# A change to a kernel

A Trainium2 kernel in raw Bass. Each change is traced through the code before it is run; then its result is given, and at the end why.

## The inputs

From the reference program:

~~~python
D_MODEL = 1024
BATCH = 1
SEQ = 512
DEPTH = 2
DEC_BATCH = 8
DEC_SEQ = 1
PAST_LEN = 4096
PAGE_SIZE = 128
N_META = 16
CHUNK = 128
RET_HEADS = 4
RET_DK = 256
RET_DV = 512
RET_QK = RET_HEADS * RET_DK
RET_V = RET_HEADS * RET_DV
ROPE_BASE = 10000.0
RW_HEADS = 16
RW_N = 64
RW_C = RW_HEADS * RW_N
LORA_W = 64
LORA_A = 64
LORA_V = 32
LORA_G = 128
RWKV_IN = 3 * RW_C + LORA_W + LORA_A + LORA_G
C_IN = 2 * RET_QK + 2 * RET_V + RWKV_IN + 2 * D_MODEL
D_FF = ((8 * D_MODEL + 3 * 256 - 1) // (3 * 256)) * 256
NORM_EPS = 1e-6
LNX_EPS = 64e-5
kernel_name = 'retnet_rwkv7_parallel_hybrid_step'
_drawn_inputs = setup_inputs
def setup_inputs(seed: int = 0) -> dict:
    key = jax.random.key(seed)
    ks = jax.random.split(key, 32)
    f32 = jnp.float32
    def nrm(k, shape, scale):
        return jax.random.normal(k, shape, f32) * scale
    return {
        'x_prompt': nrm(ks[0], (BATCH, SEQ, D_MODEL), 1.0),
        'x_sample': nrm(ks[1], (DEC_BATCH, DEC_SEQ, D_MODEL), 1.0),
        'state_ret': nrm(ks[2], (DEPTH, DEC_BATCH, RET_HEADS, RET_DK, RET_DV), 0.3),
        'state_wkv': nrm(ks[3], (DEPTH, DEC_BATCH, RW_HEADS, RW_N, RW_N), 0.5),
        'state_shift': nrm(ks[4], (DEPTH, DEC_BATCH, RWKV_IN), 1.0),
        'meta_tokens': nrm(ks[5], (N_META, D_MODEL), 1.0),
        'norm_gain': 1.0 + nrm(ks[6], (DEPTH, 4, D_MODEL), 0.05),
        'w_in': nrm(ks[7], (DEPTH, D_MODEL, C_IN), D_MODEL ** -0.5),
        'w_ret_out': nrm(ks[8], (DEPTH, RET_V, D_MODEL), RET_V ** -0.5),
        'w_rwkv_out': nrm(ks[9], (DEPTH, RW_C, D_MODEL), RW_C ** -0.5),
        'w_out': nrm(ks[10], (DEPTH, D_MODEL, D_MODEL), D_MODEL ** -0.5),
        'rwkv_mu': jax.random.uniform(ks[11], (DEPTH, RWKV_IN), f32),
        'rwkv_w0': -2.0 + nrm(ks[12], (DEPTH, RW_C), 1.0),
        'rwkv_w2': nrm(ks[13], (DEPTH, LORA_W, RW_C), 0.5 * LORA_W ** -0.5),
        'rwkv_a0': nrm(ks[14], (DEPTH, RW_C), 0.1),
        'rwkv_a2': nrm(ks[15], (DEPTH, LORA_A, RW_C), 0.5 * LORA_A ** -0.5),
        'rwkv_g2': nrm(ks[16], (DEPTH, LORA_G, RW_C), LORA_G ** -0.5),
        'rwkv_kk': 0.85 + nrm(ks[17], (DEPTH, RW_C), 0.05),
        'rwkv_ka': 1.0 + nrm(ks[18], (DEPTH, RW_C), 0.05),
        'rwkv_rk': nrm(ks[19], (DEPTH, RW_C), 0.1),
        'rwkv_lnx_w': 1.0 + nrm(ks[20], (DEPTH, RW_C), 0.05),
        'rwkv_lnx_b': nrm(ks[21], (DEPTH, RW_C), 0.02),
        'rwkv_v0': 1.0 + nrm(ks[22], (DEPTH - 1, RW_C), 0.1),
        'rwkv_v1': nrm(ks[23], (DEPTH - 1, RW_C, LORA_V), RW_C ** -0.5),
        'rwkv_v2': nrm(ks[24], (DEPTH - 1, LORA_V, RW_C), 0.5 * LORA_V ** -0.5),
        'ffn_w1': nrm(ks[25], (DEPTH, D_MODEL, D_FF), D_MODEL ** -0.5),
        'ffn_w3': nrm(ks[26], (DEPTH, D_MODEL, D_FF), D_MODEL ** -0.5),
        'ffn_w2': nrm(ks[27], (DEPTH, D_FF, D_MODEL), D_FF ** -0.5),
    }
def setup_inputs(seed=0):
    import zlib
    import numpy as np
    out = dict(_drawn_inputs(seed))
    spreads = {}
    factors = {'rwkv_lnx_b': 3.514}
    for name, (base, spread) in spreads.items():
        noise = np.random.default_rng([zlib.crc32(name.encode()), seed]).standard_normal(out[name].shape)
        drawn = base * np.exp(spread * noise) if base else spread * noise
        out[name] = jnp.asarray(drawn.astype(out[name].dtype))
    for name, factor in factors.items():
        out[name] = (out[name] * factor).astype(out[name].dtype)
    return out
~~~

## The kernel

This version passes the check below. Parts that the changes do not touch are left out, as marked.

~~~python
import math
import numpy as np
import concourse.bass as bass
from concourse import mybir
F32 = mybir.dt.float32
F32R = mybir.dt.float32r
ALU = mybir.AluOpType
ACT = mybir.ActivationFunctionType
P = 128
DEPTH, D_MODEL, SEQ, N_META, NB = 2, 1024, 512, 16, 8
KT = D_MODEL // P
TP = SEQ + N_META
T = TP + NB
HALF = T // 2
NC = 5
L = 2 * math.ceil(TP / NC / 2)
CH = [(c * L, min(L, TP - c * L)) for c in range(NC)]
HB = TP // 2
RH, DK, DV = 4, 256, 512
WH, WN = 16, 64
FF = 2816
FK = FF // P
NRW = 26
LOAD = 8
GROUP = 4
NORM_EPS, LNX_EPS = 1e-6, 64e-5
LEVELS = (2, 4, 8, 16, 32, 64)
TAB = {}
# ... lines 29 to 33 left out
    TAB[_n] = (_at, _w)
    _at += _w
NTAB = _at
PAR = {}
# ... lines 38 to 42 left out
NPAR = _at
GAMMA = [1.0 - 2.0 ** (-5.0 - h) for h in range(RH)]
def stream_order():
    out = []
    def unit(m, kt, col):
        out.extend((m, k, col) for k in range(kt))
# ... lines 49 to 81 left out
NTILES = len(stream_order())
NLOADS = NTILES // LOAD
NGROUPS = NTILES // GROUP
assert NTILES % LOAD == 0 and NLOADS % 2 == 0
class Count:
    def __init__(self, known):
        self.known = known
        self.per = dict(known.get("per", {}))
        self.now, self.sems, self.new = {}, {}, {}
    def add(self, name, event, by=1):
        self.now[name] = self.now.get(name, 0) + by
        assert event not in self.new, event
        self.new[event] = (name, self.now[name])
        return self.sems[name], by
    def after(self, *event):
        name, value = self.known.get(event, (next(iter(self.sems)), 1))
        return self.sems[name], value
    def last(self, name):
        return self.sems[name], self.now[name]
    def result(self):
        return {**self.new, "per": dict(self.now)}
def program(nc, d, known):
    C = Count(known)
# ... lines 105 to 107 left out
    for e in ("pe", "vec", "act"):
        for p in phases:
            C.sems[f"{e}_{p}"] = nc.alloc_semaphore(f"{e}_{p}")
    QUEUED = ("par_in", "lora_in", "shift_in", "dec_in", "rst_in0", "rst_in1", "rst_in2", "rst_in3", "rst_out0",
              "rst_out1", "rst_out2", "rst_out3", "pst_out", "x_parked", "x_back", "y_parked", "y_back", "gate_out0", "gate_out1", "gate_in",
              "vf_out", "vf_in", "sh_out", "ws_in0", "ws_in1", "ws_out0", "ws_out1", "wp_out")
    for n in ("act_split", "pool_split", "pool_scan", "w_full0", "w_full1", *QUEUED):
        C.sems[n] = nc.alloc_semaphore(n)
    arrived = nc.alloc_semaphore("arrived")
    of_layer = [*C.sems.values(), arrived]
    table_in, x_in, y_out = (nc.alloc_semaphore(n) for n in ("table_in", "x_in", "y_out"))
    go = {n: nc.alloc_semaphore(f"go_{n}") for n in ("pe", "act", "vec", "sp")}
    def layer_end(eng, name):
        eng.drain().then_inc(arrived, 1)
        eng.wait_ge(go[name], 1)
        eng.sem_clear(go[name])
    place = {"next": (nc.sbuf_base + 31) // 32 * 32}
    def sb(name, w):
        at_ = place[name] = place["next"]
        place["next"] += (4 * w + 31) // 32 * 32
        return nc.alloc_sbuf_tensor_at(name, [P, w], F32, offset=at_)[:]
    def parts(name, w):
        return nc.alloc_sbuf_tensor_at(name + "_parts", [P, w], F32R, offset=place[name])[:]
# ... lines 131 to 142 left out
    tab = sb("tab", NTAB)
# ... lines 144 to 146 left out
    gd = sb("gd", T)
    rows = sb("rows", 3 * KT * NC + KT * NB)
    ps = nc.alloc_psum_tensor("ps", [P, 8, 512], F32)[:]
    def tb(name, rows_=P):
        a, w = TAB[name]
        return tab[0:rows_, a:a + w]
    def pr(name, i):
        a, _ = PAR[name]
        return par[:, a + i:a + i + 1]
    def cut(region, at, *shape, rows_=P):
        n = math.prod(shape)
        v = region[0:rows_, at:at + n]
        if len(shape) == 2:
            return v.rearrange("p (a b) -> p a b", a=shape[0])
        if len(shape) == 3:
            return v.rearrange("p (a b c) -> p a b c", a=shape[0], b=shape[1])
        return v
# ... lines 164 to 171 left out
    S_AT = [sum(TP - L * i for i in range(j)) for j in range(NC + 1)]
# ... lines 173 to 183 left out
    ks_tok = cut(yy_r, 6 * DV, DK)
    vs_tok = cut(yy_r, 6 * DV + DK, DV)
    QR = [slice(32 * i, 32 * i + NB) for i in range(4)]
# ... lines 187 to 198 left out
    toks = {}
    for n in ("Vt", "Bt", "Kt"):
        toks[n] = cut(xx, at, 4, P, rows_=L); at += 4 * P
# ... lines 202 to 204 left out
    c_tok = cut(xx, 0, 8, WN, rows_=L)
    u_tok = cut(xx, 8 * L, 8, WN, rows_=L)
    W1 = KT * WN
    ws = [cut(yy, i * W1, KT, WN) for i in range(2)]
# ... lines 209 to 224 left out
    gate_b = cut(arena, 1 * KT * T, KT, T)
    def slot(name):
        return slots.get(name, 0)
    def bank2(name, rows_=P, w=HALF):
        s = slot(name)
        return ps[0:rows_, 2 * s:2 * s + 2, 0:w]
    def wide(ap, w=HALF):
        return ap.rearrange("p (a b) -> p a b", b=w)
    def tensor_engine(pe):
        with pe.Fori(0, DEPTH) as l:
            state = {"tile": 0, "use": 0}
            order = []
            def take(name):
                n = state["use"]
                state["use"] += 1
                order.append(name)
                new_slots[name] = n % 4
                if n >= 4:
                    pe.wait_ge(*C.after("free", order[n - 4]))
                return n % 4
            def mm(phase, ins, *event):
                ins.then_inc(*C.add(f"pe_{phase}", event))
                C.new["tiles before", event] = state["tile"]
            def dense(phase, name, rhs, kt, ready=None):
                s = take(name)
                high, low_ = rhs
                for i in range(kt):
                    if ready:
                        pe.wait_ge(*C.after(*ready(i)))
                    t = state["tile"]
                    state["tile"] += 1
                    g = t // GROUP
                    if t % GROUP == 0:
                        pe.wait_ge(*C.after("w low", g))
                    cols = slice(t % GROUP * P, (t % GROUP + 1) * P)
                    wh, wl = w_parts[:, g % 3, 0, cols], w_parts[:, g % 3, 1, cols]
                    for m, (w, a) in enumerate(((wh, high), (wh, low_), (wl, high))):
                        for h in range(2):
                            ins = pe.matmul(ps[:, 2 * s + h, 0:HALF], w, a[:, i, h * HALF:(h + 1) * HALF],
                                            start=(i == 0 and m == 0), stop=(i == kt - 1 and m == 2))
                    if t % GROUP == GROUP - 1:
                        mm(phase, ins, "w used", g)
                if t % GROUP == GROUP - 1:
                    C.new["mm", name] = C.new["w used", g]
                    C.new["tiles before", ("mm", name)] = state["tile"]
                else:
                    mm(phase, ins, "mm", name)
            def small(phase, name, lhs, rhs, rows_=P):
                s = take(name)
                for i, (a, b) in enumerate(zip(lhs, rhs)):
                    for h in range(2):
                        ins = pe.matmul(ps[0:rows_, 2 * s + h, 0:HALF], a, b[:, h * HALF:(h + 1) * HALF],
                                        start=(i == 0), stop=(i == len(lhs) - 1))
                mm(phase, ins, "mm", name)
            def mean_of_sum(n):
                pe.wait_ge(*C.after("square sum", n, KT - 1))
                small("norm", (n,), [tb("mean_d")], [sq_at[n][:, 0, :]])
            def mean_square(n):
                s = take((n,))
                for i in range(KT):
                    pe.wait_ge(*C.after("squared", n, i))
                    for h in range(2):
                        ins = pe.matmul(ps[:, 2 * s + h, 0:HALF], tb("mean_d"), sq_at[n][:, i, h * HALF:(h + 1) * HALF],
                                        start=(i == 0), stop=(i == KT - 1))
                mm("norm", ins, "mm", (n,))
            pe.wait_ge(table_in, 16)
            mean_of_sum("n0")
            xp = split_xn["n0"]
            for h in range(RH):
                for n in ("q0", "q1", "k0", "k1", "v0", "v1", "v2", "v3", "g0"):
                    dense("ret", (n, h), xp, KT, (lambda i: ("normed", "n0", i)) if (n, h) == ("q0", 0) else None)
                pe.wait_ge(*C.after("v copied", h))
                for c2 in range((NC + 1) // 2):
                    s = take(("vt", h, c2))
                    for c in range(min(2, NC - 2 * c2)):
                        c0, n = CH[2 * c2 + c]
                        for i in range(4):
                            ins = pe.transpose(ps[0:n, 2 * s + c, i * P:(i + 1) * P], v[:, i, c0:c0 + n], tb("id"))
                    mm("ret", ins, "mm", ("vt", h, c2))
                pe.wait_ge(*C.after("k roped", h))
                for c4 in range(2):
                    s = take(("kt", h, c4))
                    for c in range(4 * c4, min(4 * c4 + 4, NC)):
                        for i in range(2):
                            a = (c % 2) * DK + i * P
                            c0, n = CH[c]
                            ins = pe.transpose(ps[0:n, 2 * s + (c % 4) // 2, a:a + P], k[:, i, c0:c0 + n], tb("id"))
                    mm("ret", ins, "mm", ("kt", h, c4))
                s = take(("kvs", h))
                for i in range(4):
                    pe.transpose(ps[0:NB, 2 * s, i * P:(i + 1) * P], v[:, i, TP:T], tb("id"))
                for i in range(2):
                    ins = pe.transpose(ps[0:NB, 2 * s + 1, i * P:(i + 1) * P], k[:, i, TP:T], tb("id"))
                mm("ret", ins, "mm", ("kvs", h))
                for j in range(NC):
                    s = take(("sc", h, j))
                    for half in range(2):
                        a, b = max(half * HB, j * L), (half + 1) * HB
                        if a >= b:
                            continue
                        for i in range(2):
                            ins = pe.matmul(ps[0:CH[j][1], 2 * s + half, a - half * HB:HB],
                                            k[:, i, j * L:j * L + CH[j][1]], q[:, i, a:b], start=(i == 0), stop=(i == 1))
                    mm("ret", ins, "mm", ("sc", h, j))
                def outer(b):
                    s = take(("so", h, b))
                    pe.wait_ge(*C.after("k masked", h, b))
                    for i in range(2):
                        ins = pe.matmul(ps[:, 2 * s + i, :], k_row[:, b % 2, i * P:(i + 1) * P], vs_tok,
                                        start=True, stop=True)
                    mm("ret", ins, "mm", ("so", h, b))
                def query(b):
                    s = new_slots["so", h, b]
                    pe.wait_ge(*C.after("state", h, b))
                    for i in range(4):
                        for j in range(2):
                            ins = pe.matmul(ps[:, 2 * s, i:i + 1], st[b % 4][:, j, i * P:(i + 1) * P],
                                            q[:, j, TP + b:TP + b + 1], start=(j == 0), stop=(j == 1))
                    mm("ret", ins, "sample out", h, b)
# ... lines 344 to 350 left out
                for i in range(4):
                    s = take(("pv", h, i))
                    for j in range(NC):
                        if i == 0:
# ... lines 355 to 364 left out
                    if i == 1:
                        query(6)
                        query(7)
                s = take(("st", h))
                pe.wait_ge(*C.after("k rows", h))
                for i in range(2):
# ... lines 371 to 375 left out
                pe.wait_ge(*C.after("o square sum", h, 3))
                small("ret", ("on", h), [tb("mean_v")], [o_sq[:, 0, :]])
            for b in range(KT // 2):
                dense("mix", ("gw", b), xp, KT)
# ... lines 380 to 393 left out
            def rest(b):
                dense("wkv", ("rw", b), xp, KT)
                if b == 0:
                    pe.wait_ge(*C.after("tanh"))
                small("wkv", ("w", b), [lora[:, b * P:(b + 1) * P]], [low[:, 0:T]])
                small("wkv", ("a", b), [lora[:, 1024 + b * P:1024 + (b + 1) * P]], [low[:, 0:T]])
            def v_gate(b):
                small("wkv", ("vm", b), [lora[:, 3072 + b * P:3072 + (b + 1) * P]], [low[:, T:2 * T]])
# ... lines 402 to 415 left out
            def sample_step(x_, b):
# ... lines 417 to 426 left out
                if x_ == 5:
                    s = take(("sy", b))
                    pe.wait_ge(*C.after("ws new", b))
                    for hp in range(KT):
                        for e in range(2):
                            lo = slice(e * WN, (e + 1) * WN)
                            ins = pe.matmul(ps[lo, 2 * s + e, hp:hp + 1], ws[b % 2][lo, hp, :],
                                            r_[lo, hp, TP + b:TP + b + 1], start=True, stop=True)
                    mm("scan", ins, "mm", ("sy", b))
            def grams(u, name, src, half, pairs):
                (c0, n), o = CH[u[0]], u[1]
                cs, hs = slice(c0, c0 + n), slice(half * WN, (half + 1) * WN)
                s = take((name, u, half, pairs[0]))
                rk = arena[hs, 0:6 * KT * T].rearrange("p (a k t) -> p a k t", a=6, t=T)
                for m, j in enumerate(pairs):
                    ins = pe.matmul(ps[0:n, 2 * s + m // 2, (m % 2) * 2 * n:(m % 2 + 1) * 2 * n],
                                    src[hs, 4 * o + j, cs], rk[:, 0:6:5, 4 * o + j, cs], start=True, stop=True)
                mm("scan", ins, "mm", (name, u, half, pairs[0]))
            def first_grams(u):
                if u[0] == 0:
                    pe.wait_ge(*C.after("scaled", 4 * u[1] + 3))
                grams(u, "B", a_, 0, (0, 1, 2, 3))
            first_grams((0, 0))
            for c, (c0, n) in enumerate(CH):
                cs = slice(c0, c0 + n)
                for o in range(2):
                    u = (c, o)
                    def token_rows(src, tok):
                        s = take((tok, u))
                        for j in range(4):
                            ins = pe.transpose(ps[0:n, 2 * s, j * P:(j + 1) * P], src[:, 4 * o + j, cs], tb("id"))
                        mm("scan", ins, "mm", (tok, u))
                    def four(name, lhs, rhs, half):
                        s = take((name, u, half))
                        for j in range(4):
                            i = 4 * half + j
                            ins = pe.matmul(ps[0:n, 2 * s, j * n:(j + 1) * n], mats[lhs][0:n, i, 0:n],
                                            mats[rhs][0:n, i, 0:n], start=True, stop=True)
                        mm("scan", ins, "mm", (name, u, half))
                    def turned(lv, half):
                        pe.wait_ge(*C.after("DT", u, half, lv))
                        s = take((f"D{lv}", u, half))
                        for j in range(4):
                            ins = pe.transpose(ps[0:n, 2 * s, j * n:(j + 1) * n], mats["DT"][0:n, 4 * half + j, 0:n],
                                               tab[0:n, TAB["id"][0]:TAB["id"][0] + n])
                        mm("scan", ins, "mm", (f"D{lv}", u, half))
                    token_rows(v_, "Vt")
                    grams(u, "B", a_, 1, (0, 1, 2, 3))
                    fill = [lambda: grams(u, "K", k_, 0, (0, 1)), lambda: grams(u, "K", k_, 0, (2, 3)),
                            lambda: grams(u, "K", k_, 1, (0, 1)), lambda: grams(u, "K", k_, 1, (2, 3)),
                            lambda: token_rows(a_, "Bt"), lambda: token_rows(k_, "Kt")]
                    for x_, lv in enumerate(LEVELS):
                        turned(lv, 0)
# ... lines 480 to 487 left out
                        if 2 * c + o < NB:
                            sample_step(x_, 2 * c + o)
                    s = take(("C", u))
                    pe.wait_ge(*C.after("s mid", u))
                    for j in range(4):
                        pe.matmul(ps[0:n, 2 * s, j * P:(j + 1) * P], kk_[:, 4 * o + j, cs],
                                  s_mid[:, j].rearrange("p a b -> p (a b)"), start=True, stop=False)
                        for e in range(2):
                            hs = slice(e * WN, (e + 1) * WN)
                            ins = pe.matmul(ps[0:n, 2 * s, j * P + e * WN:j * P + (e + 1) * WN],
                                            mats["Gak"][0:n, 4 * e + j, 0:n], toks["Vt"][0:n, j, hs],
                                            start=False, stop=(e == 1))
                    mm("scan", ins, "mm", ("C", u))
                    sy = take(("Y", u))
                    for j in range(4):
                        pe.matmul(ps[:, 2 * sy, j * n:(j + 1) * n], s_mid[:, j].rearrange("p a b -> p (a b)"),
                                  r_[:, 4 * o + j, cs], start=(j == 0), stop=False, skip_group_check=True)
                    def add_y(lhs, m, last):
                        for j in range(4):
                            for e in range(2):
                                hs = slice(e * WN, (e + 1) * WN)
                                ins = pe.matmul(ps[hs, 2 * sy, j * n:(j + 1) * n], lhs(j, e, hs),
                                                mats[m][0:n, 4 * e + j, 0:n], start=False,
                                                stop=(last and j == 3), skip_group_check=True)
                        return ins
                    add_y(lambda j, e, hs: toks["Vt"][0:n, j, hs], "Grk", False)
                    pe.wait_ge(*C.after("C done", u))
                    pe.wait_ge(*C.after("DT", u, 1, 128))
                    s = take(("U", u))
                    for j in range(4):
                        for e in range(2):
                            i = 2 * j + e
                            ins = pe.matmul(ps[0:n, 2 * s, i * WN:(i + 1) * WN], mats["DT"][0:n, 4 * e + j, 0:n],
                                            c_tok[0:n, i, :], start=True, stop=True)
                    mm("scan", ins, "mm", ("U", u))
                    pe.wait_ge(*C.after("U done", u))
                    s = take(("S", u))
                    for j in range(4):
                        dst = ps[:, 2 * s, j * P:(j + 1) * P]
                        pe.matmul(dst, toks["Kt"][0:n, j, :], toks["Vt"][0:n, j, :], start=True, stop=False)
                        ins = pe.matmul(dst, toks["Bt"][0:n, j, :],
                                        u_tok[0:n, 2 * j:2 * j + 2, :].rearrange("p a b -> p (a b)"), start=False, stop=True)
                    mm("scan", ins, "mm", ("S", u))
                    if u != (NC - 1, 1):
                        first_grams((c, 1) if o == 0 else (c + 1, 0))
                    ins = add_y(lambda j, e, hs: u_tok[0:n, 2 * j + e, :], "Grb", True)
                    mm("scan", ins, "mm", ("Y", u))
            pe.wait_ge(*C.after("Y done", (NC - 1, 1)))
            pe.wait_ge(*C.after("sy done", NB - 1))
            pe.wait_ge(*C.after("g low"))
            for b in range(-2, KT):
                if b + 2 < KT:
                    small("out", ("mu", b + 2), [tb("blk")], [r_[:, b + 2, :]])
                if 0 <= b + 1 < KT:
                    pe.wait_ge(*C.after("yc squared", b + 1))
                    small("out", ("va", b + 1), [tb("blk")], [k_[:, b + 1, :]])
                if b >= 0:
                    small("out", ("gg", b), [lora[:, 2048 + b * P:2048 + (b + 1) * P]], [low[:, T:2 * T]])
            for b in range(KT):
                dense("out", ("wo", b), split_r, KT, (lambda i: ("r low", i)) if b == 0 else None)
# ... lines 548 to 559 left out
    def scalar_engine(act):
        with act.Fori(0, DEPTH) as l:
            def do(phase, ins, *event):
                ins.then_inc(*C.add(f"act_{phase}", event))
                act.wait_ge(*C.last(f"act_{phase}"))
            groups = {"next": 0}
            def split_weights(name):
                until = min(known.get(("tiles before", ("mm", name)), 0) // GROUP + 3, NGROUPS)
                for g in range(groups["next"], until):
                    n = g * GROUP // LOAD
                    if g * GROUP % LOAD == 0:
                        act.wait_ge(C.sems[f"w_full{n % 2}"], 16 * (n // 2 + 1))
                    if g >= 3:
                        act.wait_ge(*C.after("w used", g - 3))
                    a = g * GROUP % LOAD * P
                    act.activation(w_parts[:, g % 3, 0, :], ring[:, n % 2, a:a + GROUP * P], ACT.Copy).then_inc(
                        *C.add("act_split", ("w high", g)))
                    groups["next"] = g + 1
            def got(name):
                split_weights(name)
                act.wait_ge(*C.after("mm", name))
            def square(n, src, i):
                do("norm", act.activation(sq_at[n][:, i, :], src[:, i, :], ACT.Square), "squared", n, i)
            def high(phase, dst, src, *event):
                do(phase, act.activation(dst, src, ACT.Copy), *event)
            def high_xn(n):
                for i in range(KT):
                    act.wait_ge(*C.after("raw", n, i))
                    high("norm", split_xn[n][0][:, i, :], ntmp[n][i % 2], "x high", n, i)
            def rsqrt(phase, buf, name, eps, scale=1.0):
                got(name)
                e = TAB["eps"][0] + eps
                do(phase, act.activation(wide(buf), bank2(name), ACT.Ln, bias=tab[:, e:e + 1], scale=scale), "free", name)
                do(phase, act.activation(buf, buf, ACT.Exp, scale=-0.5), "rsqrt", name)
            act.wait_ge(x_in, 16)
            for i in range(KT):
                square("n0", x, i)
            rsqrt("norm", rs_at["n0"], ("n0",), 0)
            high_xn("n0")
            for h in range(RH):
                for i in range(4):
                    got((f"v{i}", h))
                    if i == 0 and h:
                        act.wait_ge(*C.after("mm", ("on", h - 1)))
                    do("ret", act.activation(wide(v[:, i, :]), bank2((f"v{i}", h)), ACT.Copy),
                       *(("v copied", h) if i == 3 else ("v part", h, i)))
                    C.new["free", (f"v{i}", h)] = C.new["v copied", h] if i == 3 else C.new["v part", h, i]
                def gate(i):
                    got((f"g{i}", h))
                    if i == 0 and h:
                        act.wait_ge(*C.after("o gated", h - 1))
                    do("ret", act.activation(wide(g[:, i, :]), bank2((f"g{i}", h)), ACT.Sigmoid), "g sig", h, i)
                gate(0)
                for c2 in range((NC + 1) // 2):
                    got(("vt", h, c2))
                    s = slot(("vt", h, c2))
                    c, m = 2 * c2, min(2, NC - 2 * c2)
                    n = CH[c + m - 1][1]
                    do("ret", act.activation(v_tok[0:n, c:c + m, :], ps[0:n, 2 * s:2 * s + m, :], ACT.Copy),
                       "free", ("vt", h, c2))
                for c4 in range(2):
                    got(("kt", h, c4))
                    s = slot(("kt", h, c4))
                    cl = range(4 * c4, min(4 * c4 + 4, NC))
                    for c in cl:
                        a = (c % 2) * DK
                        kd = TAB["kdec"][0] + h * NC + c
                        n = CH[c][1]
                        do("ret", act.activation(k_tok[0:n, c, :], ps[0:n, 2 * s + (c % 4) // 2, a:a + DK], ACT.Copy,
                                                 scale=tab[0:n, kd:kd + 1]), "k row", h, c)
                    C.new["free", ("kt", h, c4)] = C.new["k row", h, cl[-1]]
                C.new["k rows", h] = C.new["k row", h, NC - 1]
                got(("kvs", h))
                s = slot(("kvs", h))
                if h == 0:
                    act.wait_ge(*C.after("ks zero"))
                for a in (0, 2):
                    high("ret", vs_tok[QR[a]], ps[0:NB, 2 * s, :], "v high row", h, a)
                for a in (0, 1):
                    high("ret", ks_tok[QR[a]], ps[0:NB, 2 * s + 1, 0:DK], "k high row", h, a)
                def sample_out(b):
                    act.wait_ge(*C.after("sample out", h, b))
                    s = slot(("so", h, b))
                    do("ret", act.activation(o_all[:, 4 * h:4 * h + 4, TP + b], ps[:, 2 * s, 0:4], ACT.Copy),
                       "free", ("so", h, b))
                def o_square(i):
                    do("ret", act.activation(o_sq[:, i, :], o_all[:, 4 * h + i, :], ACT.Square), "o squared", h, i)
                for i in range(1, 4):
                    gate(i)
                    sample_out(2 * i - 2)
                    sample_out(2 * i - 1)
                for i in range(4):
                    got(("pv", h, i))
                    do("ret", act.activation(wide(o_all[:, 4 * h + i, 0:TP], HB), bank2(("pv", h, i), P, HB), ACT.Copy),
                       "free", ("pv", h, i))
                    if i == 1:
                        sample_out(6)
                        sample_out(7)
# ... lines 658 to 666 left out
            def rwkv_gate(b):
                got(("gw", b))
                if b >= 2:
                    act.wait_ge(*C.after("gate out", b - 2))
                do("mix", act.activation(wide(gw_t[b % 2]), bank2(("gw", b)), ACT.Sigmoid), "free", ("gw", b))
            for b in range(KT // 2):
                for i in range(4 * b, 4 * b + 4):
                    high("mix", split_o[0][:, i, :], o_all[:, i, :], "o high", i)
                rwkv_gate(b)
            for b in range(KT):
# ... lines 677 to 685 left out
            act.wait_ge(*C.after("y parked"))
            do("wkv", act.activation(tmp[0][:, 0:1], tab[:, TAB["id"][0]:TAB["id"][0] + 1], ACT.Copy, scale=0.0), "z0")
            do("wkv", act.activation(tmp[1][:, 0:1], tab[:, TAB["id"][0]:TAB["id"][0] + 1], ACT.Copy, scale=0.0), "z1")
            seen = []
            def raw(i):
                n = len(seen)
                seen.append(i)
                got(("rw", i))
                if n >= 2:
                    act.wait_ge(*C.after("shifted", seen[n - 2]))
                do("wkv", act.activation(wide(tmp[n % 2][:, 1:T + 1]), bank2(("rw", i)), ACT.Copy), "free", ("rw", i))
                do("wkv", act.activation(sh_new[:, i, :], tmp[n % 2][:, TP:T + 1], ACT.Copy), "shift kept", i)
# ... lines 698 to 704 left out
            got("v1")
            act.wait_ge(*C.after("low zero"))
            do("wkv", act.activation(wide(low[0:32, T:2 * T]), bank2("v1", 32), ACT.Copy), "v low")
            C.new["free", "v1"] = C.new["v low",]
            for b in range(KT):
# ... lines 710 to 727 left out
                if b == KT - 1:
                    do("wkv", act.activation(low[:, T:2 * T], gd, ACT.Sigmoid), "g low")
                split_weights(("kn", b))
                act.wait_ge(*C.after("floor", b))
# ... lines 732 to 744 left out
                    def token_rows(tok):
                        got((tok, u))
                        s = slot((tok, u))
                        do("scan", act.activation(toks[tok][0:n].rearrange("p a b -> p (a b)"), ps[0:n, 2 * s, :], ACT.Copy),
                           "free", (tok, u))
# ... lines 750 to 781 left out
            def yc_square(b):
                act.wait_ge(*C.after("yc", b))
                do("out", act.activation(k_[:, b, :], r_[:, b, :], ACT.Square), "yc squared", b)
            def high_r(b):
                act.wait_ge(*C.after("y gated", b))
                high("out", split_r[0][:, b, :], r_[:, b, :], "r high", b)
# ... lines 788 to 809 left out
            def high_h(b):
                act.wait_ge(*C.after("hidden", b))
                high("ffn", split_h[0][:, b, :], gtmp[b % 3], "hidden high", b)
# ... lines 813 to 829 left out
    def vector_engine(vec):
        with vec.Fori(0, DEPTH) as l:
            def do(phase, ins, *event):
                ins.then_inc(*C.add(f"vec_{phase}", event))
                vec.wait_ge(*C.last(f"vec_{phase}"))
            def got(name):
                vec.wait_ge(*C.after("mm", name))
            def mul(phase, out, a, b, *event):
                do(phase, vec.tensor_tensor(out, a, b, ALU.mult), *event)
            def low_part(phase, split, i, src, *event):
                do(phase, vec.tensor_tensor(split[1][:, i, :], src, split[0][:, i, :].bitcast(F32), ALU.subtract), *event)
            def sum_squares(n):
                vec.wait_ge(*C.after("squared", n, 0))
                for i in range(1, KT):
                    vec.wait_ge(*C.after("squared", n, i))
                    do("norm", vec.tensor_tensor(sq_at[n][:, 0, :], sq_at[n][:, 0, :], sq_at[n][:, i, :], ALU.add),
                       "square sum", n, i)
            def norm_add(n, src, gain):
                vec.wait_ge(*C.after("rsqrt", (n,)))
                for i in range(KT):
                    do("norm", vec.scalar_tensor_tensor(ntmp[n][0], src[:, i, :], pr("gain", gain * KT + i), rs_at[n],
                                                        ALU.mult, ALU.mult), "scaled part", n, i)
                    do("norm", vec.tensor_tensor(x[:, i, :], x[:, i, :], ntmp[n][0], ALU.add), "added", n, i)
            def norm_split(n, gain):
                def low_xn(i):
                    vec.wait_ge(*C.after("x high", n, i))
                    if n == "n0" and i == 0:
                        vec.wait_ge(*C.after("x parked"))
                    low_part("norm", split_xn[n], i, ntmp[n][i % 2], "normed", n, i)
# ... lines 859 to 864 left out
                low_xn(KT - 1)
            vec.wait_ge(table_in, 16)
            zeros = tab[:, 0:2 * DK]
            do("ret", vec.tensor_scalar(k_row, zeros.rearrange("p (a b) -> p a b", a=2), 0.0, None, ALU.mult), "k row zero")
            do("ret", vec.tensor_scalar(vs_tok, zeros, 0.0, None, ALU.mult), "vs zero")
            do("ret", vec.tensor_scalar(ks_tok, tab[:, 0:DK], 0.0, None, ALU.mult), "ks zero")
# ... lines 871 to 874 left out
            for h in range(RH):
# ... lines 876 to 881 left out
                        do("ret", vec.scalar_tensor_tensor(ra, m, sc, cos, ALU.mult, ALU.mult), "ra", t, h, i)
                        do("ret", vec.scalar_tensor_tensor(rb, n, sc, sin, ALU.mult, ALU.mult), "rb", t, h, i)
                        if i == 1:
                            C.new["free", (t + "0", h)] = C.new["free", (t + "1", h)] = C.new["rb", t, h, i]
                        do("ret", vec.tensor_tensor(dst[:, i, :], rope_a, rope_b, op),
                           *((t + " roped", h) if i else ("half roped", t, h)))
                def gate(i):
                    vec.wait_ge(*C.after("g sig", h, i))
                    mul("ret", wide(g[:, i, :]), bank2((f"g{i}", h)), wide(g[:, i, :]), "free", (f"g{i}", h))
                gate(0)
                vec.wait_ge(*C.after("k high row", h, 1))
                s = slot(("kvs", h))
                for a in (1, 3):
                    do("ret", vec.tensor_tensor(vs_tok[QR[a]], ps[0:NB, 2 * s, :], vs_tok[QR[0]].bitcast(F32), ALU.subtract),
                       "v low row", h, a)
                for a in (2, 3):
                    do("ret", vec.tensor_tensor(ks_tok[QR[a]], ps[0:NB, 2 * s + 1, 0:DK], ks_tok[QR[0]].bitcast(F32),
                                                ALU.subtract), "k low row", h, a)
                C.new["free", ("kvs", h)] = C.new["k low row", h, 3]
                def mask(b):
                    if b >= 2:
                        got(("so", h, b - 2))
                    r8 = TAB["row8"][0] + b
                    do("ret", vec.tensor_scalar(k_row[0:ROWS4, b % 2, :], ks_tok[0:ROWS4].bitcast(F32),
                                                tab[0:ROWS4, r8:r8 + 1], None, ALU.mult),
                       "k masked", h, b)
# ... lines 908 to 918 left out
                        do("ret", vec.tensor_tensor(sT[j][0:n, a - j * L:b - j * L], ps[0:n, 2 * s + half, a - half * HB:HB],
                                                    dec[0:n, a - j * L:b - j * L], ALU.mult),
                           *(("scores", h, j) if half else ("first scores", h, j)))
# ... lines 922 to 928 left out
                        do("ret", vec.scalar_tensor_tensor(st[b % 4], st[b % 4], GAMMA[h],
                                                           bank2(("so", h, b), P, 512), ALU.mult, ALU.add), "state", h, b)
# ... lines 931 to 935 left out
                    do("ret", vec.tensor_tensor(o_sq[:, 0, :], o_sq[:, 0, :], o_sq[:, i, :], ALU.add), "o square sum", h, i)
# ... lines 937 to 941 left out
            for i in range(16):
                vec.wait_ge(*C.after("o high", i))
                low_part("mix", split_o, i, o_all[:, i, :], "o low", i)
            vec.wait_ge(*C.after("pst out", RH - 1))
# ... lines 946 to 952 left out
            vec.wait_ge(*C.after("shift in"))
            def shift(i, dst):
                n = len(seen)
                seen.append(i)
                vec.wait_ge(*C.after("free", ("rw", i)))
                rw = tmp[n % 2]
                do("wkv", vec.tensor_tensor(tmp[2][:, 0:TP], rw[:, 0:TP], rw[:, 1:TP + 1], ALU.subtract), "diff", i)
                do("wkv", vec.tensor_tensor(tmp[2][:, TP:T], sh_in[:, i, :], rw[:, TP + 1:T + 1], ALU.subtract), "diff s", i)
                do("wkv", vec.scalar_tensor_tensor(dst, tmp[2][:, 0:T], pr("mu", i), rw[:, 1:T + 1], ALU.mult, ALU.add),
                   "shifted", i)
# ... lines 963 to 966 left out
            EM = math.exp(-0.5)
# ... lines 968 to 1038 left out
                    def m4(m, half):
                        return mats[m][0:n, 4 * half:4 * half + 4, 0:n]
                    def b4(name, half):
                        return ps[0:n, 2 * slot((name, u, half)), 0:4 * n].rearrange("p (a b) -> p a b", b=n)
                    def mask_(m, k=4):
                        return bcm(tb(m, n)[:, 0:n], k)
                    def gram_masks(name, half, pairs, m, which):
                        key = (name, u, half, pairs[0])
                        got(key)
                        s = slot(key)
                        for bk in range(len(pairs) // 2):
                            src = ps[0:n, 2 * s + bk, 0:4 * n].rearrange("p (a t b) -> p a t b", a=2, t=2)[:, :, which, :]
                            j = 4 * half + pairs[0] + 2 * bk
                            do("scan", vec.tensor_tensor(mats[m][0:n, j:j + 2, 0:n], src,
                                                         mask_(("incl_st", "strict_st")[which], 2), ALU.mult),
                               m, u, half, pairs[0] + 2 * bk)
                            C.new["free", key] = C.new[m, u, half, pairs[0] + 2 * bk]
# ... lines 1056 to 1093 left out
            def centre(b):
                got(("mu", b))
                do("out", vec.scalar_tensor_tensor(wide(r_[:, b, :]), bank2(("mu", b)), -1.0 / WN, wide(r_[:, b, :]),
                                                   ALU.mult, ALU.add), "yc", b)
                C.new["free", ("mu", b)] = C.new["yc", b]
            def low_r(b):
                vec.wait_ge(*C.after("r high", b))
                low_part("out", split_r, b, r_[:, b, :], "r low", b)
            def low_y(b):
                vec.wait_ge(*C.after("y high", b))
                low_part("out", split_y, b, y[:, b, :], "y low", b)
            centre(0)
# ... lines 1106 to 1132 left out
            def low_h(b):
                vec.wait_ge(*C.after("hidden high", b))
                low_part("ffn", split_h, b, gtmp[b % 3], "hidden low", b)
            for b in range(FK):
# ... lines 1137 to 1147 left out
    def bc(ap, n):
        return ap.unsqueeze(len(ap.shape)).broadcast_to([*ap.shape, n])
    def bcm(ap, n):
        return ap.unsqueeze(1).broadcast_to([ap.shape[0], n, ap.shape[1]])
    def sync_engine(sp):
        sp.dma_start(xx[:, 0:KT * T], d["x"]).then_inc(x_in, 16)
        sp.dma_start(tab, d["tab"]).then_inc(table_in, 16)
        with sp.Fori(0, DEPTH) as l:
            def dma(name, out, in_, *event):
                sp.dma_start(out, in_).then_inc(*C.add(name, event, 16))
# ... lines 1158 to 1161 left out
            def load_state(h, b):
                dma(f"rst_in{b % 4}", st[b % 4], d["sret"][bass.ds(l, 1), b, h].rearrange("a (t p) v -> p (a t) v", p=P),
                    "rst in", h, b)
# ... lines 1165 to 1187 left out
            def gate_out(b):
                sp.wait_ge(*C.after("free", ("gw", b)))
                dma(f"gate_out{b % 2}", d["gate"][:, b, :], gw_t[b % 2], "gate out", b)
# ... lines 1191 to 1205 left out
            def load_ws(b):
                dma(f"ws_in{b % 2}", ws[b % 2], d["swkv"][bass.ds(l, 1), b].rearrange("a p k v -> p (a k) v"), "ws in", b)
# ... lines 1208 to 1233 left out
    def pool_engine(pool):
        with pool.Fori(0, DEPTH) as l:
            def load(n):
                if n >= 2:
                    pool.wait_ge(*C.after("w low", (n - 1) * LOAD // GROUP - 1))
                pool.dma_start(ring[:, n % 2], d["w"][bass.ds(l * NLOADS + n, 1)].rearrange("a p n -> p (a n)")).then_inc(
                    C.sems[f"w_full{n % 2}"], 16)
# ... lines 1241 to 1244 left out
                def do(out, a_op, b_op, op, *event):
                    pool.tensor_tensor(out, a_op, b_op, op).then_inc(*C.add("pool_scan", event))
                    pool.wait_ge(*C.last("pool_scan"))
# ... lines 1248 to 1257 left out
            for g in range(NGROUPS):
# ... lines 1259 to 1266 left out
                a = g * GROUP % LOAD * P
                pool.wait_ge(*C.after("w high", g))
                pool.tensor_tensor(w_parts[:, g % 3, 1, :], ring[:, n % 2, a:a + GROUP * P], w_parts[:, g % 3, 0, :].bitcast(F32),
                                   ALU.subtract).then_inc(*C.add("pool_split", ("w low", g)))
# ... lines 1271 to 1287 left out
    def put(name, a):
        o, w = TAB[name]
        t[:a.shape[0], o:o + w] = a
# ... lines 1291 to 1301 left out
    def level(n):
        return ((a // (2 * n) == b // (2 * n)) & (a // n > b // n)) * 1.0
# ... lines 1304 to 1319 left out
def kernel(**inputs):
    import concourse.bacc as bacc
    from concourse.bass_utils import run_bass_kernel_spmd
    I = {n: np.asarray(a) for n, a in inputs.items()}
    f = np.float32
    def blocks(a):
        a = np.swapaxes(a, -1, -2)
        a = a.reshape(*a.shape[:-2], -1, P, a.shape[-1])
        return np.ascontiguousarray(np.swapaxes(a, -3, -2))
    def unblocks(a):
        a = np.swapaxes(a, -3, -2)
        a = a.reshape(*a.shape[:-3], -1, a.shape[-1])
        return np.ascontiguousarray(np.swapaxes(a, -1, -2))
# ... lines 1333 to 1338 left out
    def col(a):
        return np.swapaxes(a.reshape(DEPTH, -1, P), 1, 2)
    def twice(a):
        return np.concatenate([a[:1], a])
# ... lines 1343 to 1353 left out
    tab, dec = tables()
# ... lines 1355 to 1360 left out
    def build(known):
        nc = bacc.Bacc("TRN2", target_bir_lowering=False, num_devices=1)
        d = {n: nc.dram_tensor(f"in_{n}", list(a.shape), F32, kind="ExternalInput").ap() for n, a in arrays.items()}
        d |= {n: nc.dram_tensor(f"out_{n}", list(s), F32, kind="ExternalOutput").ap() for n, s in outs.items()}
        d |= {n: nc.dram_tensor(f"tmp_{n}", list(s), F32, kind="Internal").ap() for n, s in scratch.items()}
        return nc, program(nc, d, known)
# ... lines 1367 to 1370 left out
    got = {n: np.asarray(r[f"out_{n}"]) for n in outs}
    y = unblocks(got["y"].reshape(P, KT, T))
    def heads(a):
        a = a.reshape(*a.shape[:-3], 2, WN, KT, WN)
        n = a.ndim
        return np.ascontiguousarray(np.moveaxis(a, [n - 2, n - 4, n - 1, n - 3], [n - 4, n - 3, n - 2, n - 1])
                                    .reshape(*a.shape[:-4], WH, WN, WN))
# ... lines 1378 to 1381 left out
~~~

## The check

Each version is built for the chip and then run in the instruction-level simulator with its race detector on. The run must end, and the outputs must be finite and agree with the reference within bounds. A version can fail by a data race, a semaphore race, a deadlock, NaN or inf, wrong values, a read of memory that it has not written, or a refusal by the build. The simulator fills memory that was never written with NaN and refuses most reads of bytes that still belong to an earlier tile.

## Change 1, to the kernel above

~~~diff
--- before.py
+++ after.py
@@ -294,6 +294,13 @@
                 for n in ("q0", "q1", "k0", "k1", "v0", "v1", "v2", "v3", "g0"):
                     dense("ret", (n, h), xp, KT, (lambda i: ("normed", "n0", i)) if (n, h) == ("q0", 0) else None)
                 pe.wait_ge(*C.after("v copied", h))
+                pe.wait_ge(*C.after("k roped", h))
+                s = take(("kvs", h))
+                for i in range(4):
+                    pe.transpose(ps[0:NB, 2 * s, i * P:(i + 1) * P], v[:, i, TP:T], tb("id"))
+                for i in range(2):
+                    ins = pe.transpose(ps[0:NB, 2 * s + 1, i * P:(i + 1) * P], k[:, i, TP:T], tb("id"))
+                mm("ret", ins, "mm", ("kvs", h))
                 for c2 in range((NC + 1) // 2):
                     s = take(("vt", h, c2))
                     for c in range(min(2, NC - 2 * c2)):
@@ -301,7 +308,6 @@
                         for i in range(4):
                             ins = pe.transpose(ps[0:n, 2 * s + c, i * P:(i + 1) * P], v[:, i, c0:c0 + n], tb("id"))
                     mm("ret", ins, "mm", ("vt", h, c2))
-                pe.wait_ge(*C.after("k roped", h))
                 for c4 in range(2):
                     s = take(("kt", h, c4))
                     for c in range(4 * c4, min(4 * c4 + 4, NC)):
@@ -310,12 +316,6 @@
                             c0, n = CH[c]
                             ins = pe.transpose(ps[0:n, 2 * s + (c % 4) // 2, a:a + P], k[:, i, c0:c0 + n], tb("id"))
                     mm("ret", ins, "mm", ("kt", h, c4))
-                s = take(("kvs", h))
-                for i in range(4):
-                    pe.transpose(ps[0:NB, 2 * s, i * P:(i + 1) * P], v[:, i, TP:T], tb("id"))
-                for i in range(2):
-                    ins = pe.transpose(ps[0:NB, 2 * s + 1, i * P:(i + 1) * P], k[:, i, TP:T], tb("id"))
-                mm("ret", ins, "mm", ("kvs", h))
                 for j in range(NC):
                     s = take(("sc", h, j))
                     for half in range(2):
@@ -520,13 +520,15 @@
                             ins = pe.matmul(ps[0:n, 2 * s, i * WN:(i + 1) * WN], mats["DT"][0:n, 4 * e + j, 0:n],
                                             c_tok[0:n, i, :], start=True, stop=True)
                     mm("scan", ins, "mm", ("U", u))
-                    pe.wait_ge(*C.after("U done", u))
                     s = take(("S", u))
                     for j in range(4):
-                        dst = ps[:, 2 * s, j * P:(j + 1) * P]
-                        pe.matmul(dst, toks["Kt"][0:n, j, :], toks["Vt"][0:n, j, :], start=True, stop=False)
-                        ins = pe.matmul(dst, toks["Bt"][0:n, j, :],
-                                        u_tok[0:n, 2 * j:2 * j + 2, :].rearrange("p a b -> p (a b)"), start=False, stop=True)
+                        pe.matmul(ps[:, 2 * s, j * P:(j + 1) * P], toks["Kt"][0:n, j, :], toks["Vt"][0:n, j, :],
+                                  start=(j == 0), stop=False, skip_group_check=True)
+                    pe.wait_ge(*C.after("U done", u))
+                    for j in range(4):
+                        ins = pe.matmul(ps[:, 2 * s, j * P:(j + 1) * P], toks["Bt"][0:n, j, :],
+                                        u_tok[0:n, 2 * j:2 * j + 2, :].rearrange("p a b -> p (a b)"), start=False,
+                                        stop=(j == 3), skip_group_check=True)
                     mm("scan", ins, "mm", ("S", u))
                     if u != (NC - 1, 1):
                         first_grams((c, 1) if o == 0 else (c + 1, 0))
@@ -587,8 +589,9 @@
                     act.wait_ge(*C.after("raw", n, i))
                     high("norm", split_xn[n][0][:, i, :], ntmp[n][i % 2], "x high", n, i)
             def rsqrt(phase, buf, name, eps, scale=1.0):
+                e = TAB["eps"][0] + eps
+                do(phase, act.activation(gd[:, 0:1], tab[:, e:e + 1], ACT.Ln), "table", name)
                 got(name)
-                e = TAB["eps"][0] + eps
                 do(phase, act.activation(wide(buf), bank2(name), ACT.Ln, bias=tab[:, e:e + 1], scale=scale), "free", name)
                 do(phase, act.activation(buf, buf, ACT.Exp, scale=-0.5), "rsqrt", name)
             act.wait_ge(x_in, 16)
@@ -610,6 +613,14 @@
                         act.wait_ge(*C.after("o gated", h - 1))
                     do("ret", act.activation(wide(g[:, i, :]), bank2((f"g{i}", h)), ACT.Sigmoid), "g sig", h, i)
                 gate(0)
+                got(("kvs", h))
+                s = slot(("kvs", h))
+                if h == 0:
+                    act.wait_ge(*C.after("ks zero"))
+                for a in (0, 2):
+                    high("ret", vs_tok[QR[a]], ps[0:NB, 2 * s, :], "v high row", h, a)
+                for a in (0, 1):
+                    high("ret", ks_tok[QR[a]], ps[0:NB, 2 * s + 1, 0:DK], "k high row", h, a)
                 for c2 in range((NC + 1) // 2):
                     got(("vt", h, c2))
                     s = slot(("vt", h, c2))
@@ -629,14 +640,6 @@
                                                  scale=tab[0:n, kd:kd + 1]), "k row", h, c)
                     C.new["free", ("kt", h, c4)] = C.new["k row", h, cl[-1]]
                 C.new["k rows", h] = C.new["k row", h, NC - 1]
-                got(("kvs", h))
-                s = slot(("kvs", h))
-                if h == 0:
-                    act.wait_ge(*C.after("ks zero"))
-                for a in (0, 2):
-                    high("ret", vs_tok[QR[a]], ps[0:NB, 2 * s, :], "v high row", h, a)
-                for a in (0, 1):
-                    high("ret", ks_tok[QR[a]], ps[0:NB, 2 * s + 1, 0:DK], "k high row", h, a)
                 def sample_out(b):
                     act.wait_ge(*C.after("sample out", h, b))
                     s = slot(("so", h, b))
~~~

### Trace

1. Hunks in order.
 - PE, head loop: the `("kvs", h)` take and its six transposes move ahead of the `vt` and `kt` takes, and the `k roped` wait moves with them. This touches PSUM slots, `v` and `k`.
 - PE, scan: the `("S", u)` group splits into four Kt·Vt matmuls before the `U done` wait and four Bt·u matmuls after it. Flags become `start=(j == 0)` and `stop=(j == 3)`.
 - ACT, `rsqrt`: a new one-column Ln reads `tab[:, e:e + 1]` and writes `gd[:, 0:1]` before `got(name)`.
 - ACT, head loop: the high-row copies into `vs_tok` and `ks_tok` move ahead of the `vt` and `kt` copies.

2. Slots in head 0. Takes q0, q1, k0, k1, v0..v3, g0 are 0..8. Now kvs=9 (slot 1), vt0..2=10..12, kt0=13 (slot 1), kt1=14, sc0=15.
 - kvs waits for v1 free, vt2 for g0 free, kt0 for kvs free, sc1 for vt2 free.
 - Can kt0 starve? `free kvs` is VectorE's `k low row h 3`. It needs `gate(0)` and ACT's `k high row h 1`, and both now come before ACT's `vt` waits.
 - ACT's `got(("kvs", h))` needs PE past `k roped`, which comes from VectorE's ropes ahead of its own `gate(0)`.
 - No cycle appears, and the number of takes is unchanged.

3. Does any reader of `vs_tok` or `ks_tok` lose protection? Head h-1's last `outer` reads `vs_tok` before PE issues head h's v0, and ACT has waited for that matmul. The last `mask` precedes that outer through `k masked`. The `ks zero` wait moved with the block. In head h, `outer` waits for `k masked`, which VectorE issues after both low-row loops. `v_tok` is covered by sc1's wait for vt2 free, before `pv`. These moves hold.

4. S group bits. j=0 starts, with all 128 output partitions written, so the bank's bits clear in all four quadrants. j=1..3 then find clear bits and overwrite disjoint columns, and the Bt matmuls find set bits and add. This is the Trainium skill's PSUM rule on `has_written`: one `first_mm` in the bank, disjoint columns afterwards. Y and U hold other slots, and no other start enters the S bank in between.

5. Is Kt in SBUF before the early matmul, now that `U done` comes later? Kt's transpose take comes from the `fill` list; the lines that call it are left out. If it runs inside the level loop, C, Y, U and S are four further takes. So the take at Kt+4 is at or before S, and has waited for `("free", ("Kt", u))`, which is ACT's copy. Vt is read by C already. `u_tok` is still behind `U done`. The next unit's Vt copy needs a PE event after S. The S take waits for an item before C, just as it did, so no cycle is added.

6. The `rsqrt` write. `gd` has its own `sb` allocation. Its printed read is the `g low` sigmoid, on the same engine with a completion wait. Other uses may be in left-out lines and are not judged. The event `("table", name)` is distinct per name. The output is one F32 SBUF column, legal for ScalarE.

7. The `rsqrt` read. Who orders `tab` for ACT at the first call? `tab` is written by `sp.dma_start(tab, d["tab"]).then_inc(table_in, 16)`. ACT's first trip is `act.wait_ge(x_in, 16)`, eight `square("n0", x, i)`, then `rsqrt("norm", rs_at["n0"], ("n0",), 0)`. The squares read `x` only, and each waits only for its own `act_norm` count, 1 to 8.
 - Before the change, `got(("n0",))` came first. It waits for `pe_norm`, and PE raises that only after `pe.wait_ge(table_in, 16)`, so `tab` was ordered through PE.
 - Now `act.activation(gd[:, 0:1], tab[:, e:e + 1], ACT.Ln)` runs before that `got`. The only DMA semaphore ACT has seen is `x_in`.

8. Could `x_in` imply that the table landed? Both DMAs are issued by `sp`, x first and tab second. The Trainium skill's DMA page says two DMAs through the same engine are not ordered, and that only the full semaphore count shows that a DMA's data has landed. Here the order is even the wrong way round: the first DMA's count says nothing of the second. Eight squares give time, not order.

9. Does another path exist? `split_weights` with its `w_full` waits is inside `got`, after the new read. VectorE and PE wait for `table_in`, but ACT waits for neither of them before the Ln. The printed start of `scalar_engine` has no `table_in` wait. The DMA write of `tab` and ScalarE's read of its eps column are unordered in layer 0. Later calls follow the first `got`, so they are ordered.

10. Weighing. The kvs move and the S split close. The warm-up Ln reads `tab` with no ordering against its DMA, on every schedule, at the start of the kernel. Its result is discarded, so values would survive, and if the DMA is late the read could meet unwritten bytes. The missing ordering does not depend on timing, so the forecast is a data race on `tab`.

Verdict before the run: it fails with a data race (chance of passing: 5 in 100).

### Result

The version failed with a data race.

~~~text
RaceCondition: Single-core race (core 0)
READ(tab_58) without proper synchronization with prior op WRITE(tab_58) that updates table_in to 16, but this READ only waited on table_in >= 0. The prior op is SDMA packets on HWDGE queue of SP (qSPDynamicHW) engines 0,1,2,3,4,5,6,7,8,9,10,11,12,13,14,15 (#1 on engine 0).
Prior Instruction I-22860 :  SP DMACopy out=[dt.float32@tab_58_set:[[3162, 128], [1, 3162]]] in=[dt.float32@in_tab_set:[[3162, 128], [1, 3162]]] queue=qSPDynamicHW mode=Copy oob_is_err=True cce_op=AluOpType.bypass single_packet=False ant_dge_precooked=True  update:S[table_in]+=16
Current Instruction I-14199 : ACT Activation wait:S[act_norm]>=8 out=[dt.float32@gd_62_set:[[536, 128], [1, 1]]] in=[dt.float32@tab_58_set+576:[[3162, 128], [1, 1]], 0, 1, 0] func=ActivationFunctionType.Ln  update:S[act_norm]++1
~~~

## Trying a fix

Steps 7 to 9 found this fault. Activation I-14199, the new Ln in `rsqrt`, holds `act_norm` >= 8 but `table_in` >= 0, while DMACopy I-22860 writes `tab_58` and raises `table_in` to 16. ScalarE needs that wait before its first `rsqrt`.

~~~diff
--- before.py
+++ after.py
@@ -596,4 +596,5 @@
                 do(phase, act.activation(buf, buf, ACT.Exp, scale=-0.5), "rsqrt", name)
             act.wait_ge(x_in, 16)
+            act.wait_ge(table_in, 16)
             for i in range(KT):
                 square("n0", x, i)
~~~

The wait puts the full count of the `tab` DMA before every ScalarE read of it. `table_in` is outside `of_layer` and is raised once to 16, so layer 1 passes as the same waits on PE and VectorE do; no cycle arises, since SP issues that DMA unconditionally. The remaining risk is a second fault in left-out lines: another user of `gd[:, 0:1]`, or the point where Kt is transposed. Passing is clearly likelier. Chance of passing: 82 in 100.

The patched version passed the check.

The run confirms that no fault remains that the check reports; it does not test the kvs move or the split S group alone, and the patched version was not run on a chip. The wait cures the fault and keeps the whole change. Placed before the eight squares, it also orders them after the table's DMA, which they do not need, since they read only `x`; directly before `rsqrt("norm", rs_at["n0"], ("n0",), 0)` it would order enough.

## Why change 1 failed

The deciding rule is the one of the Trainium skill's DMA page: only the full semaphore count shows that a DMA's data has landed, and the count of a DMA issued before it, here `x_in`, says nothing of it. Before the change, ScalarE's first `rsqrt` began with `got(("n0",))`, whose matmul follows TensorE's own wait for the table, so the order came indirectly.

On a chip the unordered read is real too, but its value goes only into `gd[:, 0:1]`. The one printed reader of `gd` is the `g low` sigmoid, and the lines that fill `gd` are left out, so damage to an output is unclear (not run).

The trace in hindsight. Steps 7 to 9 decided it, and they hold against the message.

Recounted: `mean_of_sum("n0")` makes take 0, so q0 to g0 are takes 1 to 9, kvs is take 10 in slot 2, vt0 to vt2 are 11 to 13, kt0 is 14 in slot 2, kt1 is 15 and sc0 is 16; C, Y, U, S are four takes.

Step 2 is false in its absolute take numbers and slots: it leaves out the take of `("n0",)`, so each number is one too low. The waits it names (kvs for v1, vt2 for g0, kt0 for kvs, sc1 for vt2) depend only on the distance of four takes and hold.

Step 5 rested on the left-out calls of `fill`, and step 6 on the left-out uses of `gd`. The patched version keeps the kvs move, the split S group and the warm-up Ln, and the check reported nothing against them together, which settles those doubts for the simulator. The trace named no second fault.

To carry over. When an instruction is moved or added ahead of a wait on another engine's result, check whether that wait also carried the only ordering with a DMA whose buffer the instruction reads or writes. A wait on the semaphore of a DMA issued earlier on the same queue does not replace it.
